# Hybrid attention and pooling block with a seven-product gated feed-forward

A Trainium2 kernel in raw Bass, and a series of changes to it. Each change is traced through the code, then its result is given.

The kernel first runs normalisation, attention, pooling and the output projection over four blocks of 512 tokens, in the unit order of `ORDER`. The feed-forward part then runs 44 `up` units of seven split-precision products each, convolves and gates the result, and finishes with the down projection over 154 steps `sigma`. Sync and ACT issue the transfers, ACT and the vector engine make the high and low halves of the split operands, gpsimd forms sums, and PE multiplies into eight `ps` banks. The buffers made by `at` lie at fixed offsets, and the down phase reuses the bytes of the `up` phase. Order between engines comes only from semaphores such as `prod`, `t_lo`, `s_lo` and `y_added`, whose counts are worked out from the loop indices.

## The inputs

The reference program's inputs, by name, type and shape:

~~~text
x: float32 [1, 2048, 1024]
norm1_g: float32 [1, 1024]
w_in: float32 [1, 1024, 1280]
q_norm_g: float32 [1, 64]
k_norm_g: float32 [1, 64]
attn_sinks: float32 [1, 8]
pool_w: float32 [1, 4, 128, 128]
pool_b: float32 [1, 4, 128]
pool_scale: float32 [1, 512]
w_out: float32 [1, 1024, 1024]
norm2_g: float32 [1, 1024]
w_up: float32 [1, 1024, 5632]
conv_w: float32 [1, 3, 5632]
conv_b: float32 [1, 5632]
w_down: float32 [1, 2816, 1024]
~~~

## The kernel

This version passes the check below. Parts that the changes do not touch are left out, as marked.

~~~python
from contextlib import ExitStack
import concourse.bass as bass
from concourse import mybir
ALU = mybir.AluOpType
ACT = mybir.ActivationFunctionType
AX = mybir.AxisListType
F32 = mybir.dt.float32
F32R = mybir.dt.float32r
BF16 = mybir.dt.bfloat16
P = 128
T = 512
NT = T // P
D = 1024
KT = D // P
SEQ = 2048
NB = SEQ // T
HD = 64
QC = 512
KVC = 128
FF = 2816
FT = FF // P
WINDOWS = (2, 4, 8, 16)
CARRY = 16
EPS = 1e-6
NEG = -1e30
KB = 1024
ARENA = 20608
RAW, RING, LEAD, MIX = 2, 3, 2, 2
def attention_order():
    o = []
    def units(name, a, *args):
        o.extend((name, a) + arg for arg in args)
# ... lines 33 to 101 left out
    last = NB - 1
    units("o", last, (0, 0), (0, 1))
    units("t2", last - 1, ())
    units("first_weights", 0, ())
    units("o", last, (0, 2), (0, 3))
    units("first_variant", 0, ())
    units("o", last, (1, 0), (1, 1), (1, 2), (1, 3))
    units("n2", last, ())
    units("t2", last, ())
    return o
ORDER = attention_order()
UNIT_STAGES = ("pin", "kv", "q", "o")
UNIT = {}
for _s in ORDER:
    if _s[0] in UNIT_STAGES:
        UNIT[_s] = len(UNIT)
N_UNITS = len(UNIT)
def used(name, a, *args):
    return UNIT[(name, a) + args] + 1
T2_BANK = lambda a: 0 if a == NB - 2 else 4
O_BANK, KV_BANK, P_BANK, T1_BANK, KT_BANK = 4, 6, 4, 4, 0
PM_BANK = (4, 5, 4, 5)
S_BANK = (0, 2, 0, 2)
SB = 2
TS = SEQ // SB
N_UP = SB * FT
NP = 7
WSLOTS = 9
U_BANK = (0, 2, 0, 3, 1, 2, 3)
U_FIRST = (True, True, False, True, True, False, False)
KD = FT // 2
TSLOTS, SSLOTS, WRAW, GRAW = 16, 5, 3, 4
S_LEAD = 3
DOWN = [
    (((0, 0, 1),), ((0, 1, 1), (1, 1, -1)), ((0, 1, 1), (1, 1, 1))),
    (((0, 0, 1), (0, 1, 1)), ((1, 1, 1),), ((0, 0, -1), (0, 1, 1))),
    (((0, 0, 1), (1, 1, 1)), ((0, 0, 1), (1, 1, 1)), ((0, 0, 1), (1, 1, 1))),
    (((0, 1, 1), (1, 1, -1)), ((1, 0, 1), (1, 1, 1)), ((0, 0, 1),)),
    (((1, 1, 1),), ((1, 0, 1), (0, 0, -1)), ((0, 0, 1), (1, 0, 1))),
    (((1, 0, 1), (1, 1, 1)), ((0, 0, 1),), ((1, 0, 1), (1, 1, -1))),
    (((1, 0, 1), (0, 0, -1)), ((0, 0, 1), (0, 1, 1)), ((1, 1, 1),)),
]
N_S, N_T = NP * SB * KD, NP * KD
LAST_INTO = {(h, c): max(p for p in range(NP) if (h, c) in [w[:2] for w in DOWN[p][2]])
             for h in range(2) for c in range(2)}
def t_schedule():
    made = {i: [] for i in range(-S_LEAD, N_S)}
    for j in range(KD):
        made[j - S_LEAD].append(j)
    for p in range(1, NP):
        for j in range(KD):
            step = 2 * j if j < 5 else max(2 * j, j + 8)
            made[(p - 1) * SB * KD + (max(step, j + 8) if p == 1 else step)].append(p * KD + j)
    return made
T_MADE = t_schedule()
T_ORDER = [t for i in sorted(T_MADE) for t in T_MADE[i]]
assert T_ORDER == list(range(N_T))
def bass_hybrid_block(nc, x, norm1_g, w_in, q_norm_g, k_norm_g, attn_sinks, pool_w, pool_b, pool_scale,
                      w_out, norm2_g, w_up, conv_w, conv_b, w_down, out):
    x_v = x[0].rearrange("(t p) d -> p t d", p=P)
    out_v = out[0].rearrange("(t p) d -> p t d", p=P)
    w_in_v = w_in[0].rearrange("(k p) n -> p k n", p=P)
# ... lines 164 to 166 left out
    x2_d = nc.dram_tensor("x2_d", [SEQ, D], F32, kind="Internal").ap().rearrange("(t p) d -> p t d", p=P)
    h2T_d = nc.dram_tensor("h2T_d", [NB, KT, P, T], F32, kind="Internal").ap()
    gT_d = nc.dram_tensor("gT_d", [FT, P, SEQ], F32, kind="Internal").ap()
    with ExitStack() as ctx:
        def sb(name, shape, dt=F32):
            return ctx.enter_context(nc.sbuf_tensor(name, shape, dt))
        def sem(name):
            return ctx.enter_context(nc.semaphore(name))
# ... lines 175 to 196 left out
        def at(name, kib, shape, dt=F32):
            return nc.alloc_sbuf_tensor_at(name, shape, dt, offset=ARENA + int(kib * KB))
# ... lines 199 to 204 left out
        mix_hi, mix_lo = at("mix_hi", 62.375, [P, MIX, T], F32R), at("mix_lo", 66.375, [P, MIX, T], F32R)
        pw_hi, pw_lo = at("pw_hi", 70.375, [P, 4, P], F32R), at("pw_lo", 72.375, [P, 4, P], F32R)
        qT = at("qT", 74.375, [P, NT, T])
        kT = at("kT", 82.375, [P, NT, 2, 2, HD])
        xs = at("xs", 88, [P, NT, D])
        PT = at("PT", 104, [P, 2, 2, 4, P])
        v_odd = at("v_odd", 112, [P, NT, KVC])
        v_even = at("v_even", 114, [P, NT + 1, KVC])
        raw = at("raw", 116.5, [P, RAW, 1024])
        w_hi, w_lo = at("w_hi", 124.5, [P, RING, 1024], F32R), at("w_lo", 136.5, [P, RING, 1024], F32R)
        cat_hi, cat_lo = at("cat_hi", 148.5, [P, KT, T], F32R), at("cat_lo", 164.5, [P, KT, T], F32R)
        r = at("r", 180.5, [P, NT, D])
        hs = at("hs", 196.5, [P, 3, T])
        ratio = r[:, 2, 0:4 * CARRY].rearrange("p (g t) -> p g t", g=4)
        vec_rows = r[:, 0, 0:256].rearrange("p (a n) -> p a n", a=2)
        pw_in = r[:, 1, 0:512].rearrange("p (g n) -> p g n", g=4)
        vs = at("vs", 0, [P, 4, 2, T])
        rw = at("rw", 16, [P, 4, 4 * P])
        tt = at("tt", 24, [P, 4, 4 * P])
        cb = at("cb", 32, [P, 2, TS])
        k1, k5 = at("k1", 40, [P, T]), at("k5", 42, [P, T])
        ub = at("ub", 44, [P, 2, TS + 2])
        wv_hi, wv_lo = at("wv_hi", 52.125, [P, WSLOTS, 4 * P], F32R), at("wv_lo", 70.125, [P, WSLOTS, 4 * P], F32R)
        va_hi = [at(f"va_hi{i}", 88.125 + 16 * i, [P, 4, T], F32R) for i in range(NP)]
        va_lo = [at(f"va_lo{i}", 96.125 + 16 * i, [P, 4, T], F32R) for i in range(NP)]
        dw = at("dw", 0, [P, WRAW, 2, T])
        dg = at("dg", 12, [P, GRAW, 2, T])
        dtw = at("dtw", 28, [P, 2, T])
        dts = at("dts", 32, [P, 3, T])
        res = [at("res0", 38, [P, 8, D]), at("res1", 156, [P, 8, D])]
        ds_hi, ds_lo = at("ds_hi", 70, [P, SSLOTS, T], F32R), at("ds_lo", 80, [P, SSLOTS, T], F32R)
        dt_hi, dt_lo = at("dt_hi", 90.125, [P, TSLOTS, T], F32R), at("dt_lo", 122.125, [P, TSLOTS, T], F32R)
        ps = ctx.enter_context(nc.psum_tensor("ps", [P, 8, 512], F32))
        S = {name: sem(name) for name in (
            "split_hi split_lo unit_used sq1 step1 rstd1 xs1 turned1 hT_hi hT_lo p_carried p_copied win_step "
            "mix_ready pool_done m_copied mT_step mT_ready kv_done k_squared k_summed k_step k_rstd k_scaled v_kept "
            "q_done q_squared q_summed q_step q_rstd q_scaled kT_done k_placed kT_ready qT_done qT_ready score_done "
            "sm_step shift_ready exp_done inv_ready p_scaled spread_done PT_ready mix_done aT_hi aT_lo out_done "
            "out_added r_in sq2 step2 rstd2 xs2 x2_out turned2 h2_copied "
            "t13 t2 t4 u_hi u_lo prod s1 s2 s3 s4 v_hi v_lo p1_kept p5_kept c11 u2 u3 c22 c12 c21 tap2v tap2g conv "
            "tanh glu1 g_ready g_out halo_in halo_kept ub_clear "
            "t_added t_hi t_lo s_added s_hi s_lo d_used d_done y_added stored").split()}
        x_in = [sem(f"x_in{t}") for t in range(NT)]
        raw_in = [sem(f"raw_in{i}") for i in range(RAW)]
        h2_out = [sem(f"h2_out{i}") for i in range(3)]
        rw_in = [sem(f"rw_in{i}") for i in range(2)]
        vs_in = [sem(f"vs_in{i}") for i in range(4)]
        dw_in = [sem(f"dw_in{i}") for i in range(WRAW)]
        dg_in = [sem(f"dg_in{i}") for i in range(GRAW)]
        res_in = [sem(f"res_in{i}") for i in range(2)]
        vectors_in, vectors_read = sem("vectors_in"), sem("vectors_read")
        const_in, const_pool, const_cleared = sem("const_in"), sem("const_pool"), sem("const_cleared")
        const_turned, const_step, const_ready = sem("const_turned"), sem("const_step"), sem("const_ready")
        VECTORS_IN, CONST_IN, CONST_POOL, CONST_STEP, CONST_READY = 7 * 16, 6 * 16, 7, 5, 4
        def as_f32(ap):
            return ap.bitcast(F32)
        def wait(engine, name, value):
            if value > 0:
                engine.wait_ge(S[name], value)
        def tokens(t):
            return slice(t * P, (t + 1) * P)
        def h2_uses(slot, upto):
            return 16 * len(range(slot, upto, 3))
        def stored_blocks(engine, blocks):
            for slot in range(3):
                engine.wait_ge(h2_out[slot], h2_uses(slot, KT * blocks))
        def wslot(un, i):
            return (NP * un + i) % WSLOTS
        def w_source(i):
            return (rw[:, 0, :], tt[:, 0, :], rw[:, 1, :], tt[:, 1, :], tt[:, 2, :], rw[:, 3, :], tt[:, 3, :])[i]
        V_FROM = (0, 1, 2, 0, 1, 1, 3)
        def v_source_wait(engine, v, i):
            if i in (0, 2, 6):
                engine.wait_ge(vs_in[V_FROM[i]], 16 * (v + 1))
            else:
                wait(engine, {1: "s1", 3: "s3", 4: "s2", 5: "s4"}[i], v + 1)
        def tile_used(sigma):
            group, kt = divmod(sigma, KD)
            return ("d_used", (KD - 1) * group + kt + 1) if kt < KD - 1 else ("d_done", NT * (group + 1))
        def last_use_of_weights(tau):
            p, j = divmod(tau, KD)
            return tile_used((p * SB + SB - 1) * KD + j)
        def s_loads(sigma):
            return len(DOWN[sigma // (SB * KD)][0])
        def t_loads(tau):
            return len(DOWN[tau // KD][1])
        def s_landed(sigma):
            return 16 * sum(s_loads(i) for i in range(sigma % GRAW, sigma + 1, GRAW))
        def t_landed(tau):
            return 16 * sum(t_loads(i) for i in range(tau % WRAW, tau + 1, WRAW))
        def s_sums(sigma):
            return sum(s_loads(i) == 2 for i in range(sigma + 1))
        def t_sums(tau):
            return sum(t_loads(i) == 2 for i in range(tau + 1))
        def t_source(tau):
            if t_loads(tau) == 2:
                return dtw[:, (t_sums(tau) - 1) % 2, :]
            return dw[:, tau % WRAW, 0, :]
        def s_source(sigma):
            if s_loads(sigma) == 2:
                return dts[:, (s_sums(sigma) - 1) % 3, :]
            return dg[:, sigma % GRAW, 0, :]
        def evictions(group):
            return len(DOWN[group // SB][2])
        def added_before(group):
            return NT * sum(evictions(i) for i in range(group))
        def walk(stages):
            for name, a, *args in ORDER:
                if name in stages:
                    if name in UNIT_STAGES:
                        stages[name](a, UNIT[(name, a, *args)], *args)
                    else:
                        stages[name](a, *args)
        block = ctx.enter_context(nc.Block())
        @block.sync
        def _(sp):
            def load(n, src):
                wait(sp, "split_lo", n - RAW + 1)
                sp.dma_start(raw[:, n % RAW, :].rearrange("p (k n) -> p k n", k=src.shape[1]), src
                             ).then_inc(raw_in[n % RAW], 16)
            def load_x(a):
                wait(sp, "turned1", KT * a)
                for t in range(NT):
                    sp.dma_start(n1[:, t:t + 1, :], x_v[:, a * NT + t:a * NT + t + 1, :]).then_inc(x_in[t], 16)
            def pin(a, n, g):
                c = QC + 2 * KVC + g * P
                load(n, w_in_v[:, :, c:c + P])
                if a == 0 and g == 1:
                    load_constants()
# ... lines 334 to 341 left out
            def q(a, n, k):
                load(n, w_in_v[:, 2 * k:2 * k + 2, 0:QC])
            def o(a, n, h, k):
                kt = (4 + 2 * k) % KT
                load(n, w_out_v[:, kt:kt + 2, h * 512:(h + 1) * 512])
            def load_constants():
# ... lines 348 to 352 left out
                sp.dma_start(pw_in, pool_w[0].rearrange("g c d -> c g d")).then_inc(const_in, 16)
            def load_rw(un):
                wait(sp, "u_lo", NP * un)
                for s in range(2):
                    c = (un % FT) * P + s * FF
                    sp.dma_start(rw[:, 2 * s:2 * s + 2, :].rearrange("p q (k n) -> p (q k) n", k=4),
                                 w_up_v[:, :, c:c + P]).then_inc(rw_in[s], 16)
            def load_vs(v, j):
                b, c = divmod(v, 2)
                kt = 4 * (j // 2) + 2 * c
                sp.dma_start(vs[:, j], h2T_d[2 * b + j % 2, kt:kt + 2].rearrange("k p t -> p k t")
                             ).then_inc(vs_in[j], 16)
            def next_chunk(v):
                wait(sp, "v_lo", NP * (v - 1) + 4)
                load_vs(v, 0)
                wait(sp, "v_lo", NP * (v - 1) + 6)
                load_vs(v, 1)
                wait(sp, "v_lo", NP * v)
                load_vs(v, 3)
                wait(sp, "s4", v)
                load_vs(v, 2)
            def first_weights(_):
                sp.wait_ge(S["unit_used"], used("q", NB - 1, 3))
                load_rw(0)
                stored_blocks(sp, 2)
                for j in range(4):
                    load_vs(0, j)
            load_x(0)
            for row, a, src in [(0, 0, conv_w[0, 0:2].rearrange("c (f p) -> (c f) p", p=P)),
                                (88, 0, norm1_g[0].rearrange("(f p) -> f p", p=P)),
                                (96, 0, norm2_g[0].rearrange("(f p) -> f p", p=P)),
                                (104, 0, pool_b[0]), (108, 0, pool_scale[0].rearrange("(f p) -> f p", p=P)),
                                (0, 1, conv_w[0, 2].rearrange("(f p) -> f p", p=P)),
                                (44, 1, conv_b[0].rearrange("(f p) -> f p", p=P))]:
                sp.dma_start(vec_rows[row:row + src.shape[0], a, :], src).then_inc(vectors_in, 16)
            walk(dict(pin=pin, kv=kv, q=q, o=o, first_weights=first_weights))
            load_rw(1)
            next_chunk(1)
            for un in range(2, N_UP):
                load_rw(un)
                if un == 6:
                    wait(sp, "v_lo", 2 * NP)
                    wait(sp, "s4", 2)
                    stored_blocks(sp, 4)
                    for j in range(4):
                        load_vs(2, j)
                if un == FT:
                    next_chunk(3)
            def load_t(tau):
                p, j = divmod(tau, KD)
                wait(sp, "t_lo", tau - WRAW + 1)
                for i, (kh, ch, _) in enumerate(DOWN[p][1]):
                    sp.dma_start(dw[:, tau % WRAW, i:i + 1, :],
                                 w_down_v[:, kh * KD + j:kh * KD + j + 1, ch * 512:(ch + 1) * 512]
                                 ).then_inc(dw_in[tau % WRAW], 16)
            def load_s(sigma):
                group, kt = divmod(sigma, KD)
                p, s = divmod(group, SB)
                wait(sp, "s_lo", sigma - GRAW + 1)
                for i, (h, kh, _) in enumerate(DOWN[p][0]):
                    c = s * TS + h * T
                    sp.dma_start(dg[:, sigma % GRAW, i, :], gT_d[kh * KD + kt, :, c:c + T]
                                 ).then_inc(dg_in[sigma % GRAW], 16)
            wait(sp, "v_lo", 4 * NP)
            wait(sp, "s4", 4)
            wait(sp, "u_lo", NP * N_UP)
            for i in range(-S_LEAD, N_S):
                for tau in T_MADE[i]:
                    load_t(tau)
                if i + S_LEAD < N_S:
                    if i + S_LEAD == 0:
                        sp.wait_ge(S["g_out"], 16 * (N_UP - 1))
                    load_s(i + S_LEAD)
                if i == 2:
                    sp.wait_ge(S["g_out"], 16 * N_UP)
                    wait(sp, "prod", NP * N_UP)
                    for s in range(SB):
                        sp.dma_start(res[s][:], x2_d[:, 8 * s:8 * s + 8, :]).then_inc(res_in[s], 16)
        @block.tensor
        def _(pe):
            def passes(out_ap, l_hi, l_lo, r_hi, r_lo, first, last):
                pe.matmul(out_ap, l_hi, r_hi, start=first, stop=False, skip_group_check=True)
                pe.matmul(out_ap, l_hi, r_lo, start=False, stop=False, skip_group_check=True)
                return pe.matmul(out_ap, l_lo, r_hi, start=False, stop=last, skip_group_check=True)
            def by_token(n, k, units, per_unit, place, left, signal, tile_wait, tiles_of_bank=1):
                pe.wait_ge(S["split_lo"], n + 1)
# ... lines 439 to 481 left out
            def pm(a, g):
# ... lines 483 to 490 left out
                passes(ps[:, PM_BANK[g], :], pw_hi[:, g, :], pw_lo[:, g, :], mix_hi[:, g % MIX, :],
                       mix_lo[:, g % MIX, :], True, True).then_inc(S["pool_done"], 1)
            def h_left(i, t):
                return hT_hi[:, i, tokens(t)], hT_lo[:, i, tokens(t)]
            def kv(a, n, k):
                def tile_wait(t):
                    if t == 0:
                        pe.wait_ge(S["p_copied"], 4 * a + 4)
                        wait(pe, "h2_copied", KT * (a - 1))
# ... lines 500 to 502 left out
                def tile_wait(t):
                    if t == 0:
                        wait(pe, "aT_lo", NT * (a - 1) + 3)
                    elif t == 2:
                        wait(pe, "aT_lo", NT * a)
                by_token(n, k, 4, 2, lambda t: ps[:, t, :], h_left, "q_done", tile_wait)
            def kt(a):
                pe.wait_ge(S["k_scaled"], 2 * a + 2)
                pe.wait_ge(S["q_scaled"], NT * a + 1)
                for t in range(NT):
                    mm = pe.transpose(ps[:, KT_BANK, tokens(t)], xs[:, t, QC:QC + KVC], ident[:])
                mm.then_inc(S["kT_done"], 1)
# ... lines 515 to 523 left out
            def s(a, t):
# ... lines 525 to 528 left out
                for c in range(2):
                    for j in range(2):
                        q = slice((2 * c + j) * P, (2 * c + j + 1) * P)
                        for v in range(2):
                            rows = slice(v * HD, (v + 1) * HD)
                            mm = pe.matmul(ps[:, S_BANK[t] + v, q], qT[rows, t, q],
                                           kT[rows, t, c].rearrange("p a d -> p (a d)"), start=True, stop=True)
                mm.then_inc(S["score_done"], 1)
            def sp(a, t):
# ... lines 538 to 546 left out
            def av(a, t):
                pe.wait_ge(S["PT_ready"], NT * a + t + 1)
                for v in range(2):
                    d = slice(v * HD, (v + 1) * HD)
                    for c, window in enumerate((v_even, v_odd)):
                        for i in range(2):
# ... lines 553 to 555 left out
                            mm = pe.matmul(o, window[:, t, d], PT[:, t % 2, v, 2 * c:2 * c + 2, q],
                                           start=True, stop=True)
                mm.then_inc(S["mix_done"], 1)
            def o(a, n, h, k):
# ... lines 560 to 596 left out
            def up(un):
# ... lines 598 to 601 left out
                for i in range(NP):
# ... lines 603 to 607 left out
                    for k in range(4):
                        if f == 0 and k % 2 == 0:
                            pe.wait_ge(S["v_lo"], NP * (2 * b + k // 2) + i + 1)
                        c = slice(k * P, (k + 1) * P)
                        mm = passes(ps[:, bank0 + U_BANK[i], :], wv_hi[:, w, c], wv_lo[:, w, c],
                                    va_hi[i][:, k, :], va_lo[i][:, k, :], U_FIRST[i] and k == 0, k == 3)
                    mm.then_inc(S["prod"], 1)
            for un in range(N_UP):
                up(un)
            for sigma in range(N_S):
                group, kt = divmod(sigma, KD)
                p, s_ = divmod(group, SB)
                tau = p * KD + kt
                pe.wait_ge(S["s_lo"], sigma + 1)
                pe.wait_ge(S["t_lo"], tau + 1)
                for t in range(NT):
                    if kt == 0 and group < 2:
                        pe.wait_ge(S["c21"], N_UP - 1 + group)
                        pe.wait_ge(S["c11"], N_UP - 1 + group)
                    elif kt == 0:
                        pe.wait_ge(S["y_added"], added_before(group - 2) + evictions(group - 2) * (t + 1))
                    l = tokens(t)
                    mm = passes(ps[:, 4 * (group % 2) + t, :], ds_hi[:, sigma % SSLOTS, l], ds_lo[:, sigma % SSLOTS, l],
                                dt_hi[:, tau % TSLOTS, :], dt_lo[:, tau % TSLOTS, :], kt == 0, kt == KD - 1)
                    if kt == KD - 1:
                        mm.then_inc(S["d_done"], 1)
# ... lines 634 to 636 left out
        def _(act):
            a_ = nc.scalar
            def split(n):
                if n >= N_UNITS:
                    return
                wait(act, "unit_used", n - RING + 1)
                act.wait_ge(raw_in[n % RAW], 16 * (n // RAW + 1))
                a_.activation(w_hi[:, n % RING, :], raw[:, n % RAW, :], ACT.Copy).then_inc(S["split_hi"], 1)
            def tile_done(name, value, n, t):
                if t < NT - 1:
                    act.wait_ge(S[name], value)
                else:
                    act.wait_ge(S["unit_used"], n + 1)
            def square(i, a, t, buf):
# ... lines 651 to 655 left out
                else:
                    act.wait_ge(S["sq1"], NT * min(a + 3, NB))
                    wait(act, "sq2", NT * a)
                a_.activation(junk[:], buf[:, t, :], ACT.Square, accum_out=ss[i][:, t:t + 1]
# ... lines 660 to 691 left out
            def pm(a, g):
                act.wait_ge(S["pool_done"], 4 * a + g + 1)
                a_.activation(mf[:, g, :], ps[:, PM_BANK[g], :], ACT.Identity, bias=pbias[:, g:g + 1],
                              scale=pscale[:, g:g + 1]).then_inc(S["m_copied"], 1)
# ... lines 696 to 729 left out
            def qt(a):
                for t in range(NT):
                    act.wait_ge(S["qT_done"], NT * a + t + 1)
                    a_.activation(qT[:, t, :], ps[:, t, :], ACT.Copy, scale=gq[:, 0:1]).then_inc(S["qT_ready"], 1)
# ... lines 734 to 755 left out
            def o(a, n, h, k):
                split(n + LEAD)
# ... lines 758 to 767 left out
                def store(n):
                    act.wait_ge(S["h2_copied"], n + 1)
                    act.dma_start(h2T_d[a, n % KT], hs[:, n % 3, :]).then_inc(h2_out[n % 3], 16)
# ... lines 771 to 782 left out
            def hi(un, i):
                if un >= N_UP:
                    return
                n = NP * un + i
                wait(act, "prod", n - WSLOTS + 1)
                if i in (0, 2, 5):
                    act.wait_ge(rw_in[0 if i < 5 else 1], 16 * (un + 1))
# ... lines 790 to 792 left out
            def v_hi(v, i):
                v_source_wait(act, v, i)
                b, c = divmod(v, 2)
                wait(act, "prod", (NP * (FT * b - 1) + i + 1) if b else 0)
                a_.activation(va_hi[i][:, 2 * c:2 * c + 2, :], vs[:, V_FROM[i]], ACT.Copy).then_inc(S["v_hi"], 1)
            def first_weights(_):
                wait(act, "score_done", NT * NB)
                wait(act, "mT_ready", 4 * NB)
                for i in range(NP):
                    hi(0, i)
            def first_variant(_):
                act.wait_ge(S["spread_done"], NT * NB)
                v_hi(0, 0)
# ... lines 806 to 819 left out
            def tanh(un):
                act.wait_ge(S["conv"], 4 * un + 4)
                wait(act, "halo_kept", min(un + 1, FT))
                a_.activation(ub[:, 0, 2:], cb[:, 0, :], ACT.Tanh, scale=0.5).then_inc(S["tanh"], 1)
            def store_g(un):
                act.wait_ge(S["g_ready"], un + 1)
                b, f = divmod(un, FT)
                act.dma_start(gT_d[f, :, b * TS:(b + 1) * TS], cb[:, 1, :]).then_inc(S["g_out"], 16)
            def up(un):
                bank0 = 4 * (un % 2)
                head = un % FT == 0
                tail = un % FT == FT - 1 and un + 1 < N_UP
                v = 2 * (un // FT) + 1
                if head:
# ... lines 834 to 841 left out
                hi(un + 1, 1)
                act.wait_ge(S["prod"], NP * un + 1)
                wait(act, "c21", un)
                a_.activation(k1[:], ps[:, bank0, :], ACT.Copy).then_inc(S["p1_kept"], 1)
# ... lines 846 to 850 left out
                hi(un + 1, 3)
                act.wait_ge(S["prod"], NP * un + 2)
                wait(act, "c22", un)
                a_.activation(k5[:], ps[:, bank0 + 2, :], ACT.Copy).then_inc(S["p5_kept"], 1)
                if tail:
                    v_hi(v + 1, 1)
                act.wait_ge(S["prod"], NP * un + 3)
                wait(act, "glu1", un)
                a_.activation(ub[:, 0, 2:2 + T], ps[:, bank0, :], ACT.Copy).then_inc(S["c11"], 1)
                if tail:
                    v_hi(v + 1, 2)
                hi(un + 1, 4)
                if un:
                    store_g(un - 1)
                hi(un + 1, 5)
                if tail:
                    v_hi(v + 1, 3)
                hi(un + 1, 6)
                if tail:
                    v_hi(v + 1, 4)
                tap2(un, 1)
                if tail:
                    v_hi(v + 1, 5)
                    v_hi(v + 1, 6)
            act.wait_ge(S["h2_copied"], KT * NB)
            wait(act, "turned2", KT * NB)
            wait(act, "x2_out", 16 * NT * NB)
            stored_blocks(act, NB)
            for i in range(1, NP):
                v_hi(0, i)
            for un in range(N_UP):
                up(un)
            tap2(N_UP - 1, 0)
            tanh(N_UP - 1)
            def t_hi(tau):
                if tau >= TSLOTS:
                    wait(act, *last_use_of_weights(tau - TSLOTS))
                else:
                    wait(act, "prod", NP * (N_UP - 1) + (2 if tau < 15 else 3))
                if t_loads(tau) == 2:
                    act.wait_ge(S["t_added"], t_sums(tau))
                else:
                    act.wait_ge(dw_in[tau % WRAW], t_landed(tau))
                a_.activation(dt_hi[:, tau % TSLOTS, :], t_source(tau), ACT.Copy).then_inc(S["t_hi"], 1)
            def s_hi(sigma):
                if sigma >= SSLOTS:
                    wait(act, *tile_used(sigma - SSLOTS))
                else:
                    wait(act, "prod", NP * (N_UP - 1) + min(6 + sigma, 7))
                if s_loads(sigma) == 2:
                    act.wait_ge(S["s_added"], s_sums(sigma))
                else:
                    act.wait_ge(dg_in[sigma % GRAW], s_landed(sigma))
                a_.activation(ds_hi[:, sigma % SSLOTS, :], s_source(sigma), ACT.Copy).then_inc(S["s_hi"], 1)
            def store_y(group, t):
                p, b = divmod(group, SB)
                done = 0
                for h, c, _ in DOWN[p][2]:
                    done += 1
                    if LAST_INTO[h, c] == p:
                        act.wait_ge(S["y_added"], added_before(group) + evictions(group) * t + done)
                        tile = 4 * h + t
                        act.dma_start(out_v[:, 8 * b + tile:8 * b + tile + 1, c * 512:(c + 1) * 512],
                                      res[b][:, tile:tile + 1, c * 512:(c + 1) * 512]).then_inc(S["stored"], 16)
            for i in range(-S_LEAD, N_S):
                for tau in T_MADE[i]:
                    t_hi(tau)
                if i == -1:
                    store_g(N_UP - 1)
                if i + S_LEAD < N_S:
                    s_hi(i + S_LEAD)
                if i >= KD and 1 <= i % KD <= NT:
                    store_y(i // KD - 1, i % KD - 1)
            for t in range(NT):
                store_y(NP * SB - 1, t)
            act.wait_ge(S["stored"], 16 * SB * 16)
        @block.vector
        def _(dve):
# ... lines 929 to 936 left out
            def tile_done(name, value, n, t):
                if t < NT - 1:
                    dve.wait_ge(S[name], value)
                else:
                    dve.wait_ge(S["unit_used"], n + 1)
# ... lines 942 to 947 left out
            def t1(a):
                for dt in range(KT):
                    dve.wait_ge(S["hT_hi"], KT * a + dt + 1)
                    v.scalar_tensor_tensor(hT_lo[:, dt, :], ps[:, T1_BANK + dt % 4, :], gain[0][:, dt:dt + 1],
                                           as_f32(hT_hi[:, dt, :]), ALU.mult, ALU.subtract).then_inc(S["hT_lo"], 1)
# ... lines 953 to 981 left out
            def pin(a, n, g):
                split(n + LEAD)
# ... lines 984 to 997 left out
                def summed(t):
                    dve.wait_ge(S["q_squared"], NT * a + t + 1)
                    v.tensor_reduce(ss_q[:, t, :], xs[:, t, 0:QC].rearrange("p (h d) -> p h d", h=8),
                                    AX.X, ALU.add).then_inc(S["q_summed"], 1)
# ... lines 1002 to 1016 left out
                def pair(ap):
                    return ap.rearrange("p t (h d) -> p t h d", h=2)
                def k_of(i):
                    return xs[:, 2 * i:2 * i + 2, QC:QC + KVC]
# ... lines 1021 to 1046 left out
            SM_S, SM_INV = (0, 2, 6, 8), (5, 6, 11, 12)
            def s(a, t):
# ... lines 1049 to 1058 left out
                dve.wait_ge(S["sm_step"], 12 * a + SM_S[t] + 1)
                v.scalar_tensor_tensor(shift[:, t, :], mx[:, t, :], -1.0, neg_sink[:], ALU.mult, ALU.min
                                       ).then_inc(S["sm_step"], 1)
                dve.wait_ge(S["sm_step"], 12 * a + SM_S[t] + 2)
# ... lines 1063 to 1066 left out
            def av(a, t):
                dve.wait_ge(S["aT_hi"], NT * a + t + 1)
                v.tensor_tensor(cat_lo[:, 0:4, tokens(t)], ps[:, S_BANK[t], :].rearrange("p (j q) -> p j q", j=4),
                                as_f32(cat_hi[:, 0:4, tokens(t)]), ALU.subtract).then_inc(S["aT_lo"], 1)
# ... lines 1071 to 1086 left out
            def lo(un, i):
                if un >= N_UP:
                    return
                dve.wait_ge(S["u_hi"], NP * un + i + 1)
# ... lines 1091 to 1093 left out
            def v_lo(n, i):
                dve.wait_ge(S["v_hi"], NP * n + i + 1)
                c = n % 2
                v.tensor_tensor(va_lo[i][:, 2 * c:2 * c + 2, :], vs[:, V_FROM[i]],
                                as_f32(va_hi[i][:, 2 * c:2 * c + 2, :]), ALU.subtract).then_inc(S["v_lo"], 1)
            def first_weights(_):
                for i in range(NP):
                    lo(0, i)
            def first_variant(_):
                v_lo(0, 0)
# ... lines 1104 to 1117 left out
            def glu1(un):
                dve.wait_ge(S["tanh"], un + 1)
                v.scalar_tensor_tensor(cb[:, 0, :], ub[:, 0, 2:], 1.0, cb[:, 0, :], ALU.add, ALU.mult
                                       ).then_inc(S["glu1"], 1)
            def glu2(un):
                dve.wait_ge(S["glu1"], un + 1)
                v.scalar_tensor_tensor(cb[:, 1, :], cb[:, 0, :], 0.5, cb[:, 1, :], ALU.mult, ALU.mult
                                       ).then_inc(S["g_ready"], 1)
            def up(un):
                bank0 = 4 * (un % 2)
                head = un % FT == 0
                tail = un % FT == FT - 1 and un + 1 < N_UP
                n = 2 * (un // FT) + 1
                h0, h1 = slice(2, 2 + T), slice(2 + T, 2 + 2 * T)
# ... lines 1132 to 1157 left out
                if tail:
                    v_lo(n + 1, 3)
                dve.wait_ge(S["prod"], NP * un + 5)
                dve.wait_ge(S["p1_kept"], un + 1)
                v.tensor_tensor(k1[:], ps[:, bank0 + 1, :], k1[:], ALU.add).then_inc(S["u2"], 1)
                dve.wait_ge(S["u2"], un + 1)
                wait(dve, "halo_kept", min(un, FT))
                v.tensor_tensor(ub[:, 1, h1], ps[:, bank0 + 3, :], k1[:], ALU.add).then_inc(S["u3"], 1)
                dve.wait_ge(S["u3"], un + 1)
                dve.wait_ge(S["p5_kept"], un + 1)
                v.tensor_tensor(ub[:, 1, h1], ub[:, 1, h1], k5[:], ALU.add).then_inc(S["c22"], 1)
                lo(un + 1, 6)
                if tail:
                    v_lo(n + 1, 4)
                dve.wait_ge(S["prod"], NP * un + 6)
                v.tensor_tensor(ub[:, 1, h0], ps[:, bank0 + 2, :], k1[:], ALU.add).then_inc(S["c12"], 1)
                dve.wait_ge(S["prod"], NP * un + 7)
                v.tensor_tensor(ub[:, 0, h1], ps[:, bank0 + 3, :], k1[:], ALU.add).then_inc(S["c21"], 1)
                if tail:
                    v_lo(n + 1, 5)
                    v_lo(n + 1, 6)
            for i in range(1, NP):
                v_lo(0, i)
            for un in range(N_UP):
                up(un)
            last = N_UP - 1
            tap(last, 1, 1)
            tap(last, 0, 1)
            tap(last, 1, 0)
            tap(last, 0, 0)
            glu1(last)
            glu2(last)
            def t_lo(tau):
                if tau < TSLOTS:
                    wait(dve, "prod", NP * (N_UP - 1) + (4 if tau < 15 else 5))
                dve.wait_ge(S["t_hi"], tau + 1)
                v.tensor_tensor(dt_lo[:, tau % TSLOTS, :], t_source(tau), as_f32(dt_hi[:, tau % TSLOTS, :]), ALU.subtract
                                ).then_inc(S["t_lo"], 1)
            def s_add(sigma):
                if s_loads(sigma) == 1:
                    return
                dve.wait_ge(dg_in[sigma % GRAW], s_landed(sigma))
                before = [i for i in range(sigma) if s_loads(i) == 2][-3:]
                if len(before) == 3:
                    wait(dve, "s_lo", before[0] + 1)
                minus = DOWN[sigma // (SB * KD)][0][1][2] < 0
                v.tensor_tensor(s_source(sigma), dg[:, sigma % GRAW, 0, :], dg[:, sigma % GRAW, 1, :],
                                ALU.subtract if minus else ALU.add).then_inc(S["s_added"], 1)
            def s_lo(sigma):
                dve.wait_ge(S["s_hi"], sigma + 1)
                v.tensor_tensor(ds_lo[:, sigma % SSLOTS, :], s_source(sigma), as_f32(ds_hi[:, sigma % SSLOTS, :]),
                                ALU.subtract).then_inc(S["s_lo"], 1)
            def evict(group, t):
                p, b = divmod(group, SB)
                dve.wait_ge(S["d_done"], NT * group + t + 1)
                if group < SB:
                    dve.wait_ge(res_in[b], 16)
                bank = ps[:, 4 * (group % 2) + t, :]
                for h, c, sign in DOWN[p][2]:
                    y = res[b][:, 4 * h + t, c * 512:(c + 1) * 512]
                    v.tensor_tensor(y, y, bank, ALU.add if sign > 0 else ALU.subtract).then_inc(S["y_added"], 1)
            s_add(0)
            for i in range(-S_LEAD, N_S):
                for tau in T_MADE[i]:
                    t_lo(tau)
                if i + S_LEAD + 1 < N_S:
                    s_add(i + S_LEAD + 1)
                if i + S_LEAD < N_S:
                    s_lo(i + S_LEAD)
                if i >= KD and i % KD < NT:
                    evict(i // KD - 1, i % KD)
            for t in range(NT):
                evict(NP * SB - 1, t)
        @block.gpsimd
        def _(pool):
            g_ = nc.gpsimd
            def inverse_root(dst, src, count, width, step, k_step, done):
                g_.tensor_scalar(dst, src, 1.0 / width, EPS, ALU.mult, ALU.add).then_inc(S[step], 1)
                pool.wait_ge(S[step], k_step)
                g_.tensor_tensor(dst, dst, half_neg[:, 0:count], ALU.pow).then_inc(S[done], 1)
# ... lines 1238 to 1243 left out
            def n1_(a):
                norm(0, a)
            def n2_(a):
                norm(1, a)
            def pin(a, n, g):
                if g == 3 and a == 0:
                    g_.tensor_copy(v_even[:, 0, :], v_even[:, NT, :]).then_inc(S["v_kept"], 1)
            def q(a, n, k):
                for t in range(NT) if k == 3 else ():
                    pool.wait_ge(S["q_summed"], NT * a + t + 1)
                    inverse_root(ss_q[:, t, :], ss_q[:, t, :], 8, HD, "q_step", NT * a + t + 1, "q_rstd")
            def kv(a, n, k):
                for i in range(2) if k == 1 else ():
                    pool.wait_ge(S["k_summed"], 2 * a + i + 1)
                    both = ss_k[:, 2 * i:2 * i + 2, :].rearrange("p t h -> p (t h)")
                    inverse_root(both, both, 4, HD, "k_step", 2 * a + i + 1, "k_rstd")
# ... lines 1260 to 1265 left out
            def av(a, t):
                if t == 3 and a + 1 < NB:
                    pool.wait_ge(S["mix_done"], NT * a + NT)
                    g_.tensor_copy(v_even[:, 0, :], v_even[:, NT, :]).then_inc(S["v_kept"], 1)
            def combine(un):
                if un >= N_UP:
                    return
                for s_ in range(2):
# ... lines 1274 to 1280 left out
            def sum1(n):
                pool.wait_ge(vs_in[1], 16 * (n + 1))
                pool.wait_ge(vs_in[3], 16 * (n + 1))
                g_.tensor_tensor(vs[:, 1], vs[:, 1], vs[:, 3], ALU.add).then_inc(S["s1"], 1)
# ... lines 1285 to 1293 left out
            def first_weights(_):
                combine(0)
                sum1(0)
# ... lines 1297 to 1310 left out
            def keep_halo(un):
                if un < FT:
                    pool.wait_ge(S["c21"], un + 1)
                    g_.tensor_copy(halo[:, un, :, :], ub[:, :, TS:TS + 2]).then_inc(S["halo_kept"], 1)
            def bring_halo(un):
                if un >= FT:
                    wait(pool, "conv", 4 * un)
                    g_.tensor_copy(ub[:, :, 0:2], halo[:, un - FT, :, :]).then_inc(S["halo_in"], 1)
# ... lines 1319 to 1324 left out
            sums234(1)
            for un in range(N_UP):
                tail = un == FT - 1
                if tail:
                    sum1(2)
                if un == FT:
                    sum1(3)
                    sums234(3)
                combine(un + 1 if un else N_UP)
                if tail:
                    sums234(2)
                bring_halo(un)
                keep_halo(un)
            def t_add(tau):
# ... lines 1339 to 1341 left out
                n = t_sums(tau) - 1
                before = [i for i in range(tau) if t_loads(i) == 2][-2:]
                if n >= 2:
                    wait(pool, "t_lo", before[0] + 1)
                minus = DOWN[tau // KD][1][1][2] < 0
                g_.tensor_tensor(t_source(tau), dw[:, tau % WRAW, 0, :], dw[:, tau % WRAW, 1, :],
# ... lines 1348 to 1350 left out
_INS = ["x", "norm1_g", "w_in", "q_norm_g", "k_norm_g", "attn_sinks", "pool_w", "pool_b", "pool_scale",
        "w_out", "norm2_g", "w_up", "conv_w", "conv_b", "w_down"]
_OUTS = [((1, SEQ, D), "float32")]
def kernel(**inputs):
# ... lines 1355 to 1357 left out
    from concourse.bass_utils import run_bass_kernel_spmd as _run
    nc = _bacc.Bacc("TRN2", target_bir_lowering=False, num_devices=1)
    arrays, args = {}, []
    for name in _INS:
        a = _np.ascontiguousarray(inputs[name])
        arrays[f"in_{name}_dram"] = a
        args.append(nc.dram_tensor(f"in_{name}_dram", a.shape, _mybir.dt.from_np(a.dtype), kind="ExternalInput").ap())
    for i, (shape, dtype) in enumerate(_OUTS):
        dt = _mybir.dt.from_np(_np.dtype(dtype))
        args.append(nc.dram_tensor(f"out_{i}_dram", shape, dt, kind="ExternalOutput").ap())
    bass_hybrid_block(nc, *args)
    r = _run(nc, [arrays], core_ids=[0])
    got = tuple(r.results[0][f"out_{i}_dram"] for i in range(len(_OUTS)))
    return got[0]
~~~

## The check

Each version is built for the chip and then run in the instruction-level simulator with its race detector on. The run must end, and the outputs must be finite and agree with the reference within bounds. A version can fail by a data race (a PSUM bank conflict among them), a semaphore race, a deadlock, NaN or inf, wrong values, a read of memory that it has not written, or a refusal by the build. The simulator fills memory that was never written with NaN and refuses most reads of bytes that still belong to an earlier tile.

## Change 1, to the kernel above

~~~diff
--- before.py
+++ after.py
@@ -896,7 +896,7 @@
                 if sigma >= SSLOTS:
                     wait(act, *tile_used(sigma - SSLOTS))
                 else:
-                    wait(act, "prod", NP * (N_UP - 1) + min(6 + sigma, 7))
+                    wait(act, "prod", NP * (N_UP - 1) + min(5 + sigma, 7))
                 if s_loads(sigma) == 2:
                     act.wait_ge(S["s_added"], s_sums(sigma))
                 else:
@@ -1189,7 +1189,7 @@
             glu2(last)
             def t_lo(tau):
                 if tau < TSLOTS:
-                    wait(dve, "prod", NP * (N_UP - 1) + (4 if tau < 15 else 5))
+                    wait(dve, "prod", NP * (N_UP - 1) + 4)
                 dve.wait_ge(S["t_hi"], tau + 1)
                 v.tensor_tensor(dt_lo[:, tau % TSLOTS, :], t_source(tau), as_f32(dt_hi[:, tau % TSLOTS, :]), ALU.subtract
                                 ).then_inc(S["t_lo"], 1)
~~~

The change lowers the `prod` count that `s_hi` waits for on its first `ds_hi` tiles by one, and makes `t_lo` wait for four products of the last unit at every first-use `dt_lo` slot. Two things are to be checked: whether `s_hi(0)` writes `ds_hi` only after the PE's last reads of the `wv_hi` and `wv_lo` slots beneath it, and whether `t_lo(15)` writes only after the last read of `va_hi[4]`.

`ds_hi` starts at 70 KiB, so slot 0 lies over the end of `wv_hi` slot 8 and most of `wv_lo` slot 0. `wslot(43, i)` is (301 + i) % 9: product 4 uses slot 8, product 5 slot 0, product 6 slot 1. `s_hi(0)` now waits for `prod` 306, one short of product 5, and `s_hi(1)` for 307, one short of product 6. Both follow `tanh(N_UP - 1)` on the ACT queue. That call overwrites `ub[:, 0, 2:]`, whose columns `h1` the last `c21` add wrote. The kernel passes the race detector with that pair, so ACT is already ordered behind the add, and the add waited for `NP * un + 7`, 308. All weight slots have been read when `s_hi(0)` starts.

`dt_lo` slot 15 covers 152.125 to 154.125 KiB, the start of `va_hi[4]`, last read by product 4, which raises `prod` to 306. `t_lo(15)` waits for 305. Ahead of it on the same FIFO queue, `up(N_UP - 1)` waited for 306, 307 and 308, so the read is over.

Verdict: it passes the check.

Result: the version passed the check.

## Change 2, to the kernel above

~~~diff
--- before.py
+++ after.py
@@ -127,11 +127,13 @@
 N_UP = SB * FT
 NP = 7
 WSLOTS = 9
-U_BANK = (0, 2, 0, 3, 1, 2, 3)
-U_FIRST = (True, True, False, True, True, False, False)
+U_BANK = (0, 1, 2, 3, 0, 2, 3)
+U_FIRST = (True, True, True, True, False, False, False)
+V_PRODUCT = (0, 2, 1, 3, 4, 5, 6)
 KD = FT // 2
 TSLOTS, SSLOTS, WRAW, GRAW = 16, 5, 3, 4
 S_LEAD = 3
+RES_STEPS = tuple(range(2, 34, 2))
 DOWN = [
     (((0, 0, 1),), ((0, 1, 1), (1, 1, -1)), ((0, 1, 1), (1, 1, 1))),
     (((0, 0, 1), (0, 1, 1)), ((1, 1, 1),), ((0, 0, -1), (0, 1, 1))),
@@ -251,7 +253,7 @@
         vs_in = [sem(f"vs_in{i}") for i in range(4)]
         dw_in = [sem(f"dw_in{i}") for i in range(WRAW)]
         dg_in = [sem(f"dg_in{i}") for i in range(GRAW)]
-        res_in = [sem(f"res_in{i}") for i in range(2)]
+        res_in = [sem(f"res_in{i}") for i in range(4)]
         vectors_in, vectors_read = sem("vectors_in"), sem("vectors_read")
         const_in, const_pool, const_cleared = sem("const_in"), sem("const_pool"), sem("const_cleared")
         const_turned, const_step, const_ready = sem("const_turned"), sem("const_step"), sem("const_ready")
~~~

The change gives `U_BANK` and `U_FIRST` a new bank order, adds the tables `V_PRODUCT` and `RES_STEPS`, and makes four `res_in` semaphores instead of two. Two things are to be checked: whether each `ps` bank read for `k5`, `c11` and `u2` holds, at the `prod` count waited for, the products that read expects, and whether each `U_FIRST` matmul opens its bank only after that bank's last reader.

`k5` copies `ps[:, bank0 + 2, :]` once `prod` reaches `NP * un + 2`, so it expects its product among the unit's first two. The old `U_BANK` put product 1 in bank 2, and the next write there was product 5. The new one sends product 1 to bank 1 and product 2 to bank 2. At `prod` 2 in unit 0, bank 2 holds no product of the unit, yet the copy is released.

`U_FIRST[2]` is now True, so product 2's `k == 0` matmul opens bank 2. `prod` orders a product before its reader; the reverse order needs PE to wait for the reader. The diff moves the write from product 5 up to product 2 and moves no wait with it. The ACT read and the PE write can meet in one bank on all partitions, which the Trainium skill (PSUM — Partial Sum Buffer) describes as a collision that the hardware does not arbitrate.

`c11` also reads bank 0 at the third product while product 4 has still to add there. `k5` stands ahead of it, so bank 2 is met first.

Verdict: it fails with a data race.

Result: the version failed with a data race.

~~~text
PsumBankConflict: PSUM bank conflict (core 0): PE WRITE(ps) and the earlier Activation READ(ps) both use PSUM bank 2, partitions 0-31, and nothing orders them: the earlier instruction is Activation instruction #606 and engine PE is only synchronized with Activation instructions through #603. Two engines may not access one 2048-byte PSUM bank within the same 32-partition quadrant at the same time, reads included and whether or not their bytes overlap (here partitions 0-127 on Activation and 0-127 on PE): the bank is one single-ported RAM per partition and the hardware does not arbitrate. On trn2 the NEFF runs to completion and NRT reports TRAINIUM_NC_ERROR_TYPE_PSUM_COLLISION (NRT_EXEC_COMPLETED_WITH_ERR, code 1004), a colliding read can return corrupted data and a colliding Activation or DVE write is mostly dropped; measured for every pairing of a PE write, an Activation read or write and a DVE read or write in one block, clean across quadrants and across banks. Order the two with a semaphore wait, or put them on different banks. (neuron-cc's scheduler fences such pairs, in a pass concourse does not run; Tile serializes the accesses to each PSUM bank.)
[cut]
~~~

## Change 3, to the kernel above

~~~diff
--- before.py
+++ after.py
@@ -886,7 +886,7 @@
                 if tau >= TSLOTS:
                     wait(act, *last_use_of_weights(tau - TSLOTS))
                 else:
-                    wait(act, "prod", NP * (N_UP - 1) + (2 if tau < 15 else 3))
+                    wait(act, "prod", NP * (N_UP - 1) + 2)
                 if t_loads(tau) == 2:
                     act.wait_ge(S["t_added"], t_sums(tau))
                 else:
@@ -1189,7 +1189,7 @@
             glu2(last)
             def t_lo(tau):
                 if tau < TSLOTS:
-                    wait(dve, "prod", NP * (N_UP - 1) + (4 if tau < 15 else 5))
+                    wait(dve, "prod", NP * (N_UP - 1) + 4)
                 dve.wait_ge(S["t_hi"], tau + 1)
                 v.tensor_tensor(dt_lo[:, tau % TSLOTS, :], t_source(tau), as_f32(dt_hi[:, tau % TSLOTS, :]), ALU.subtract
                                 ).then_inc(S["t_lo"], 1)
~~~

The change drops the special case for tile 15 in `t_hi` and `t_lo`, so every first-use slot waits for two and four products of the last unit respectively. Two things are to be checked: whether `t_hi(15)` writes `dt_hi` only after the PE's last read of the `va_hi[2]` bytes beneath it, and whether `t_lo(15)` writes `dt_lo` only after the last read of `va_hi[4]`.

`dt_hi` slot 15 lies at 120.125 to 122.125 KiB, the first 2 KiB of `va_hi[2]`. Product 2 of unit 43 reads it last and raises `prod` to 304, while `t_hi(15)` now waits for 303. `t_hi(15)` also waits for `dw_in[0]` to reach `t_landed(15)`, 160, whose last 16 come from `load_t(15)`. The sync queue issues that load after `wait(sp, "t_lo", tau - WRAW + 1)`, which is 13, so after `t_lo(12)` has finished. `t_lo(12)` stands on the vector queue behind `up(N_UP - 1)`, whose `c21` waited for `NP * un + 7`, 308. This chain places the write behind all seven products.

`dt_lo` slot 15 lies at 152.125 to 154.125 KiB, the first 2 KiB of `va_hi[4]`, read last by product 4 at `prod` 306. `t_lo(15)` waits for 305 by itself. On its own queue, the `u2` add of `up(N_UP - 1)` waited for `NP * un + 5`, 306, and the queue is strict FIFO, so `t_lo(15)` writes after that read.

Verdict: it passes the check.

Result: the version passed the check.

## Change 4, to the kernel above

~~~diff
--- before.py
+++ after.py
@@ -302,7 +302,7 @@
             return dw[:, tau % WRAW, 0, :]
         def s_source(sigma):
             if s_loads(sigma) == 2:
-                return dts[:, (s_sums(sigma) - 1) % 3, :]
+                return dts[:, (s_sums(sigma) - 1) % 2, :]
             return dg[:, sigma % GRAW, 0, :]
         def evictions(group):
             return len(DOWN[group // SB][2])
@@ -386,9 +386,8 @@
                                 (44, 1, conv_b[0].rearrange("(f p) -> f p", p=P))]:
                 sp.dma_start(vec_rows[row:row + src.shape[0], a, :], src).then_inc(vectors_in, 16)
             walk(dict(pin=pin, kv=kv, q=q, o=o, first_weights=first_weights))
-            load_rw(1)
             next_chunk(1)
-            for un in range(2, N_UP):
+            for un in range(1, N_UP):
                 load_rw(un)
                 if un == 6:
                     wait(sp, "v_lo", 2 * NP)
~~~

The change rotates the sums of `s_source` through two `dts` slots instead of three, and issues `next_chunk(1)` before `load_rw(1)` on the sync queue. Two things are to be checked: whether `s_add` writes a `dts` slot only after `s_hi` and `s_lo` have read the sum two back, and whether the `v_lo` and `s4` waits in `next_chunk(1)` can be met before `load_rw(1)` is issued.

`DOWN[0][0]` has one load and `DOWN[1][0]` has two, so sums start at sigma 22, and sums 22, 23 and 24 take `dts` slots 0, 1 and 0. `s_lo(22)` reads slot 0 at step 19; `s_add(24)` writes it at step 20. For `s_add(24)`, `before` is [22, 23], so `len(before) == 3` is false and only `dg_in[0]` is waited for. `load_s(24)` waits for `s_lo` 21, the end of `s_lo(20)`. `t_lo(21)`, issued in between, waits for `t_hi`. The ACT read is settled, since `s_lo(22)` waited for `s_hi`. No semaphore covers the end of `s_lo(22)`, so write and read race. The Trainium skill (VectorE: DVE Perf Modes) reports stale data for a same-engine read after a write; this is a write after a read in a FIFO queue, so it is the check's rule that breaks.

`next_chunk(1)` waits for `v_lo` 4, 6, 7 and `s4` 1. `v_hi(0, i)` and `v_lo(0, i)` precede their engines' `up` loops, and `v_hi(0, 5)` already waited for `s4` 1. Neither call reads `load_rw(1)`'s weights; the gpsimd lines that raise `s4` are left out.

Verdict: it fails with a data race.

Result: the version failed with a data race.

~~~text
RaceCondition: Single-core race (core 0)
WRITE(dts_98) without proper synchronization with prior op READ(dts_98) which is DVE instruction #1290, but this WRITE is only synchronized with DVE instructions through #1287.
Prior Instruction I-17433 : DVE TensorTensor wait:S[s_hi]>=23 out=[dt.float32r@ds_lo_102_set+1024:[[2560, 128], [1, 512]]] in=[dt.float32@dts_98_set:[[1536, 128], [1, 512]], dt.float32@ds_hi_101_set+1024:[[2560, 128], [1, 512]]] op=AluOpType.subtract  update:S[s_lo]++1
Current Instruction I-17437 : DVE TensorTensor wait:S[dg_in0]>=128 out=[dt.float32@dts_98_set:[[1536, 128], [1, 512]]] in=[dt.float32@dg_96_set:[[4096, 128], [1, 512]], dt.float32@dg_96_set+512:[[4096, 128], [1, 512]]] op=AluOpType.add  update:S[s_added]++1
~~~

## Change 5, on top of change 3

~~~diff
--- before.py
+++ after.py
@@ -230,10 +230,10 @@
         dw = at("dw", 0, [P, WRAW, 2, T])
         dg = at("dg", 12, [P, GRAW, 2, T])
         dtw = at("dtw", 28, [P, 2, T])
-        dts = at("dts", 32, [P, 3, T])
-        res = [at("res0", 38, [P, 8, D]), at("res1", 156, [P, 8, D])]
-        ds_hi, ds_lo = at("ds_hi", 70, [P, SSLOTS, T], F32R), at("ds_lo", 80, [P, SSLOTS, T], F32R)
-        dt_hi, dt_lo = at("dt_hi", 90.125, [P, TSLOTS, T], F32R), at("dt_lo", 122.125, [P, TSLOTS, T], F32R)
+        dts = at("dts", 32, [P, 2, T])
+        res = [at("res0", 36, [P, 8, D]), at("res1", 152.125, [P, 8, D])]
+        ds_hi, ds_lo = at("ds_hi", 68, [P, SSLOTS, T], F32R), at("ds_lo", 78, [P, SSLOTS, T], F32R)
+        dt_hi, dt_lo = at("dt_hi", 88.125, [P, TSLOTS, T], F32R), at("dt_lo", 120.125, [P, TSLOTS, T], F32R)
         ps = ctx.enter_context(nc.psum_tensor("ps", [P, 8, 512], F32))
         S = {name: sem(name) for name in (
             "split_hi split_lo unit_used sq1 step1 rstd1 xs1 turned1 hT_hi hT_lo p_carried p_copied win_step "
@@ -302,7 +302,7 @@
             return dw[:, tau % WRAW, 0, :]
         def s_source(sigma):
             if s_loads(sigma) == 2:
-                return dts[:, (s_sums(sigma) - 1) % 3, :]
+                return dts[:, (s_sums(sigma) - 1) % 2, :]
             return dg[:, sigma % GRAW, 0, :]
         def evictions(group):
             return len(DOWN[group // SB][2])
@@ -896,7 +896,7 @@
                 if sigma >= SSLOTS:
                     wait(act, *tile_used(sigma - SSLOTS))
                 else:
-                    wait(act, "prod", NP * (N_UP - 1) + min(6 + sigma, 7))
+                    wait(act, "prod", NP * (N_UP - 1) + min(5 + sigma, 7))
                 if s_loads(sigma) == 2:
                     act.wait_ge(S["s_added"], s_sums(sigma))
                 else:
@@ -1197,9 +1197,6 @@
                 if s_loads(sigma) == 1:
                     return
                 dve.wait_ge(dg_in[sigma % GRAW], s_landed(sigma))
-                before = [i for i in range(sigma) if s_loads(i) == 2][-3:]
-                if len(before) == 3:
-                    wait(dve, "s_lo", before[0] + 1)
                 minus = DOWN[sigma // (SB * KD)][0][1][2] < 0
                 v.tensor_tensor(s_source(sigma), dg[:, sigma % GRAW, 0, :], dg[:, sigma % GRAW, 1, :],
                                 ALU.subtract if minus else ALU.add).then_inc(S["s_added"], 1)
~~~

The change cuts `dts` to two slots, moves `res`, `ds_hi`, `ds_lo`, `dt_hi` and `dt_lo` down, lowers the `prod` wait in `s_hi`, and removes the `s_lo` wait from `s_add`. Two things are to be checked: whether `s_add` overwrites a `dts` slot only after `s_hi` and `s_lo` have read it, and whether each moved buffer is first written after the last access to the bytes beneath it.

`dts` holds two slots and sums exist from sigma 22 on, the first step of `DOWN[1][0]` with two loads. Sum 22 goes to slot 0, 23 to slot 1, 24 to slot 0. `s_hi(22)` is finished before `s_lo(22)` starts, through `dve.wait_ge(S["s_hi"], sigma + 1)`. `s_lo(22)` is issued at step 19 and `s_add(24)` at step 20, and the one wait left in `s_add` is `dg_in[0]`. Its transfer comes from `load_s(24)`, held for `s_lo` 21, which covers `s_lo(20)` and not `s_lo(22)`. The write of slot 0 races that read. Both stand on one FIFO queue, but the detector asks for a semaphore. The two slots leave later sums open too, and the deleted guard first applied at `s_add(25)`; `s_add(24)` is met first.

The moved buffers fit. `dt_hi`, 88.125 to 120.125 KiB, covers products 0 and 1; `dt_lo`, to 152.125, products 2 and 3. `ds_hi` slot 0 ends inside `wv_hi` slot 8, last read by product 4, and waits for five products. The `res` loads wait for `prod` 308.

Verdict: it fails with a data race.

Result: the version failed with a data race.

~~~text
RaceCondition: Single-core race (core 0)
WRITE(dts_98) without proper synchronization with prior op READ(dts_98) which is DVE instruction #1290, but this WRITE is only synchronized with DVE instructions through #1287.
Prior Instruction I-17433 : DVE TensorTensor wait:S[s_hi]>=23 out=[dt.float32r@ds_lo_102_set+1024:[[2560, 128], [1, 512]]] in=[dt.float32@dts_98_set:[[1024, 128], [1, 512]], dt.float32@ds_hi_101_set+1024:[[2560, 128], [1, 512]]] op=AluOpType.subtract  update:S[s_lo]++1
Current Instruction I-17437 : DVE TensorTensor wait:S[dg_in0]>=128 out=[dt.float32@dts_98_set:[[1024, 128], [1, 512]]] in=[dt.float32@dg_96_set:[[4096, 128], [1, 512]], dt.float32@dg_96_set+512:[[4096, 128], [1, 512]]] op=AluOpType.add  update:S[s_added]++1
~~~

## Change 6, to the kernel above

~~~diff
--- before.py
+++ after.py
@@ -886,7 +886,7 @@
                 if tau >= TSLOTS:
                     wait(act, *last_use_of_weights(tau - TSLOTS))
                 else:
-                    wait(act, "prod", NP * (N_UP - 1) + (2 if tau < 15 else 3))
+                    wait(act, "prod", NP * (N_UP - 1) + 2)
                 if t_loads(tau) == 2:
                     act.wait_ge(S["t_added"], t_sums(tau))
                 else:
~~~

The change makes `t_hi` wait for two products of the last unit at every first-use `dt_hi` slot, where tile 15 waited for three. Two things are to be checked: whether `t_hi(15)` writes `dt_hi` only after the PE's last read of the `va_hi[2]` bytes beneath it, and whether the `conv` wait in `tanh(N_UP - 1)` places `t_hi` behind all products of the last unit.

`dt_hi` begins at 90.125 KiB, so slot 15 takes 120.125 to 122.125, the first quarter of `va_hi[2]`. PE reads that quarter last in product 2 of unit 43, which raises `prod` to 304; the printed wait of `t_hi(15)` is now 303. `t_loads(15)` is 1, so the call also waits for `dw_in[0]` at 160, which `load_t(15)` completes. That load is issued after `t_lo` reaches 13. Every `t_lo` follows `up(N_UP - 1)` on the vector queue, and its last wait there is `prod` 308. `t_hi(15)` therefore writes after product 2.

`tanh(N_UP - 1)` precedes every `t_hi` on the ACT queue and waits for `conv` 4 * 43 + 4 = 176. It overwrites `ub[:, 0, 2:]`, whose columns `h1` come from the last `c21` add. The kernel passes the race detector with that pair, and the diff leaves those lines alone, so ACT has been ordered behind `c21`. That add itself waited for 308, so all products of the last unit precede every `t_hi`.

Verdict: it passes the check.

Result: the version passed the check.

## Change 7, to the kernel above

~~~diff
--- before.py
+++ after.py
@@ -1189,7 +1189,7 @@
             glu2(last)
             def t_lo(tau):
                 if tau < TSLOTS:
-                    wait(dve, "prod", NP * (N_UP - 1) + (4 if tau < 15 else 5))
+                    wait(dve, "prod", NP * (N_UP - 1) + 4)
                 dve.wait_ge(S["t_hi"], tau + 1)
                 v.tensor_tensor(dt_lo[:, tau % TSLOTS, :], t_source(tau), as_f32(dt_hi[:, tau % TSLOTS, :]), ALU.subtract
                                 ).then_inc(S["t_lo"], 1)
~~~

The change makes `t_lo` wait for four products of the last unit at every first-use `dt_lo` slot, where tile 15 waited for five. Two things are to be checked: whether `t_lo(15)` writes `dt_lo` only after the PE's last read of the `va_hi[4]` bytes beneath it, and whether the `prod` waits in the vector engine's `up(N_UP - 1)` order every later `t_lo` behind that product.

`dt_lo` begins at 122.125 KiB with slots of 2 KiB, so slot 15 takes 152.125 to 154.125, the first quarter of `va_hi[4]`. Its last reader is product 4 of unit 43, whose final matmul brings `prod` to 301 + 5 = 306. `t_lo(15)` now waits for 305, which product 3 supplies. That wait alone would leave product 4 open, but order also comes from earlier on the vector queue.

There `up(N_UP - 1)` waits for `NP * un + 5`, 306, ahead of the `u2` add, for 307 ahead of `c12` and for 308 ahead of `c21`. The loop `for un in range(N_UP)` ends before the first `t_lo` is issued, and a wait holds everything behind it on that queue. The Trainium skill (TensorE: Matmul & The Clock Gate) states that matmuls complete in program order, so `prod` 308 means that every matmul of products 0 to 6 is done. `t_lo(15)` writes after the last read of `va_hi[4]`, and so does every other first-use `t_lo`.

Verdict: it passes the check.

Result: the version passed the check.
